# A change to a kernel

A Trainium2 kernel in Tile. Each change is traced through the code before it is run; then its result is given, and at the end why.

## The inputs

From the reference program:

~~~python
D_MODEL = 1024
BATCH = 1
SEQ = 256
DEPTH = 1
SB_HEADS = 8
SB_HEAD_DIM = 64
SB_WIDTH = SB_HEADS * SB_HEAD_DIM
SB_BLOCK = 128
GLA_HEADS = 4
GLA_DK = 64
GLA_DV = 128
GLA_KW = GLA_HEADS * GLA_DK
GLA_VW = GLA_HEADS * GLA_DV
GLA_RANK = 16
GLA_TAU = 16.0
GLA_CHUNK = 64
D_FF = 2816
CONV_WIDTH = 3
EPS = 1e-6
IN_SIZES = (SB_WIDTH, SB_WIDTH, SB_WIDTH,
            GLA_KW, GLA_KW, GLA_VW, GLA_VW,
            GLA_RANK,
            D_MODEL, D_MODEL)
IN_TOTAL = sum(IN_SIZES)
D_POOL = D_MODEL // 2
POOL_WINDOWS = (2, 4, 8, 16)
N_POOL_GROUPS = len(POOL_WINDOWS)
POOL_GROUP_DIM = D_POOL // N_POOL_GROUPS
V_HEAD_DIM = 64
N_HEADS = (D_MODEL // 2) // V_HEAD_DIM
D_ATTN = N_HEADS * V_HEAD_DIM
D_MIX = D_POOL + D_ATTN
QK_NOPE_DIM = 64
QK_ROPE_DIM = 32
QK_DIM = QK_NOPE_DIM + QK_ROPE_DIM
Q_LORA_RANK = D_MODEL // 4
KV_LORA_RANK = D_MODEL // 8
ROPE_THETA = 10000.0
Q_BLOCK = 128
D_IN_PROJ = D_POOL + Q_LORA_RANK + KV_LORA_RANK + QK_ROPE_DIM
N_EXPERTS = 32
def setup_inputs(seed=0):
    out = dict(first_inputs(seed))
    for name, value in second_inputs(seed + 1).items():
        if name != "x":
            out[name + "_2"] = value
    return out
def setup_inputs(seed=0):
    import zlib
    import numpy as np
    out = dict(_drawn_inputs(seed))
    spreads = {}
    factors = {'b_gate': 2.955, 'conv_b': 3.005, 'b_gate_up_2': 8.0, 'b_down_2': 8.0, 'b_router_2': 3.091}
    for name, (base, spread) in spreads.items():
        noise = np.random.default_rng([zlib.crc32(name.encode()), seed]).standard_normal(out[name].shape)
        drawn = base * np.exp(spread * noise) if base else spread * noise
        out[name] = __import__('jax').numpy.asarray(drawn.astype(out[name].dtype))
    for name, factor in factors.items():
        out[name] = (out[name] * factor).astype(out[name].dtype)
    return out
~~~

## The kernel

This version passes the check below. Parts that the changes do not touch are left out, as marked.

~~~python
from contextlib import ExitStack
import numpy as np
import concourse.bass as bass
import concourse.tile as tile
from concourse import mybir
F32 = mybir.dt.float32
F32R = mybir.dt.float32r
BF16 = mybir.dt.bfloat16
I32 = mybir.dt.int32
U32 = mybir.dt.uint32
AF = mybir.ActivationFunctionType
OP = mybir.AluOpType
AX = mybir.AxisListType
PSUM = bass.MemoryType.PSUM
PE = mybir.EngineType.PE
P = 128
T = 256
D = 1024
DC = 8
# ... lines 20 to 42 left out
NVEC = _n
CST = {}
_n = 0
for _name, _w in (("suf", 128), ("ugla", 128), ("sbmask", 128), ("glamask", 128),
                  ("rope", 8)):
    CST[_name] = (_n, _n + _w)
    _n += _w
NCST = _n
CS1 = {}
_n = 0
for _name, _w in (("mlamask", 128), ("invcnt", 64), ("ksel", 64)):
    CS1[_name] = (_n, _n + _w)
    _n += _w
NCS1 = _n
CS2 = {}
_n = 0
for _name, _w in (("ident", 128), ("uex", 128), ("iota", 256), ("iota32", 32), ("pow2", 32), ("sel", 32), ("selb", 64),
                 ("swap", 32)):
    CS2[_name] = (_n, _n + _w)
    _n += _w
NCS2 = _n
TWO_PI = 6.283185307179586
MAGIC = 12582912.0
PI_LO = 3.1415925
TWO_PI_PARTS = (6.28125, 0.0019350051879882812, 3.0199159795074593e-07)
W_IN_ORDER = (("gqk", 1536), ("gv", 2048), ("sbq", 0), ("sbk", 512), ("sbv", 1024), ("gr", 2560),
              ("gs0", 3088), ("gs1", 3600), ("gg0", 4112), ("gg1", 4624))
def constants():
    i = np.arange(P)
    c, c1 = (np.zeros((P, n), np.float32) for n in (NCST, NCS1))
    def put(name, v):
        (a, b), m = (CST[name], c) if name in CST else (CS1[name], c1)
        m[:, a:b] = v
    put("suf", np.where(i[:, None] >= i[None, :], -1.0, 0.0))
    same = (i[:, None] // 64) == (i[None, :] // 64)
    put("ugla", np.where(same & (i[:, None] <= i[None, :]), 1.0 / 16.0, 0.0))
    put("sbmask", np.where(i[:, None] < i[None, :], 0.0, NEG))
    put("mlamask", np.where(i[None, :] <= i[:, None], 0.0, NEG))
    put("glamask", np.where(same & (i[:, None] <= i[None, :]), 1.0, 0.0))
    t = np.arange(16)
    put("invcnt", np.concatenate([1.0 / np.minimum(t + 1, w) for w in (2, 4, 8, 16)])[None, :])
    r = np.zeros((P, 8), np.float32)
    half = 16
    inv = (np.float32(10000.0) ** (-np.arange(half, dtype=np.float32) / np.float32(half))).astype(np.float32)
    for p in range(P):
        j = p % 32
        r[p, 0] = inv[j % 16]
        cos = (p // 32) % 2 == 0
        r[p, 1] = -1.0 if cos else 0.0
        r[p, 2] = np.float32(np.pi / 2) if cos else 0.0
        r[p, 3] = 0.0 if cos else (-1.0 if j < 16 else 1.0)
    put("rope", r)
    put("ksel", np.where((i[:, None] < 64) & (i[:, None] % 32 == np.arange(64)[None, :] % 32), 1.0, 0.0))
    d = np.zeros((P, NCS2), np.float32)
    for name, v in (("ident", np.eye(P)), ("uex", np.where(i[:, None] < i[None, :], 1.0, 0.0)),
                    ("iota", (np.arange(4 * CAP) + 1)[None, :]), ("iota32", np.arange(32)[None, :]),
                    ("sel", np.where(i[:, None] % 32 == np.arange(32)[None, :], 1.0, 0.0)),
                    ("selb", np.where((i[:, None] % 32 == np.arange(64)[None, :] % 32) &
                                      (i[:, None] // 32 % 2 == np.arange(64)[None, :] // 32), 1.0, 0.0)),
                    ("swap", ((np.arange(32) >= HOT_FROM) & (np.arange(32) <= HOT_TO))[None, :]),
                    ("pow2", 2.0 ** (np.arange(32) % 16)[None, :])):
        a, b = CS2[name]
        d[:, a:b] = v
    return c, c1, d
def layout(inp):
    a = {k: np.asarray(v) for k, v in inp.items()}
    o = {}
    o["xT"] = a["x"][0].T.reshape(DC, P, T).transpose(1, 0, 2)
    col = lambda v: np.asarray(v).reshape(-1, P).T
    vec = np.zeros((P, NVEC), np.float32)
    for name, v in (("norm_mix", a["norm_mix_g"]), ("b_gate", a["b_gate"]), ("gla_norm", a["gla_norm_g"]),
                    ("norm_ffn", a["norm_ffn_g"]), ("conv_w", a["conv_w"]), ("conv_b", a["conv_b"]),
                    ("norm_final", a["norm_final_g"]), ("attn_norm", a["g_attn_norm_2"]),
                    ("b_pool", a["b_pool_2"]), ("pool_scale", a["pool_scale_2"]), ("q_a", a["g_q_a_2"]),
                    ("kv_a", a["g_kv_a_2"]), ("out_pool", a["g_out_pool_2"]), ("out_attn", a["g_out_attn_2"])):
        s, e = VEC[name]
        vec[:, s:e] = col(v)
    o["vecs"] = vec
    o["cst"], o["cst1"], o["cst2"] = constants()
    w = a["w_in"][0]
# ... lines 123 to 128 stand in the diff
    o["wout"] = np.stack([kp(a["w_out"][0][:, s:s + 512]) for s in (0, 512)])
    wf = a["w_ffn_in"][0]
    o["wfi"] = np.stack([kp(np.concatenate([wf[:, b:b + 128] for b in
                                            (256 * j, 2816 + 256 * j, 256 * j + 128, 2944 + 256 * j)], 1))
                         for j in range(11)])
    o["wfo"] = kp(a["w_ffn_out"][0])
    w2 = a["w_in_2"][0]
    kr = w2[:, 896:928]
    o["win2"] = np.stack([kp(np.concatenate([w2[:, 512:896]] + [kr, kr[:, 16:], kr[:, :16]] * 2, 1)), kp(w2[:, :512])])
    wq = a["w_q_b_2"][0].reshape(256, 8, 96)
    o["wq"] = kp(np.concatenate([wq, wq[:, :, 80:96], wq[:, :, 64:80]], 2).reshape(256, 1024))
    wkv = a["w_kv_b_2"][0].reshape(128, 8, 128)
    o["wkv"] = np.concatenate([wkv[:, :, :64].reshape(128, 512), wkv[:, :, 64:].reshape(128, 512)], 1)
    o["wpool"] = a["w_pool_2"][0].transpose(1, 0, 2)
    o["pos"] = a["positions_2"]
    o["wo2"] = kp(a["w_out_2"][0])
    o["gf2"] = np.concatenate([col(a["g_ffn_norm_2"]), col(a["g_final_2"])], 1)
    o["wr"] = kp(a["w_router_2"][0])
    o["br"] = a["b_router_2"]
    wgu = a["w_gate_up_2"][0].reshape(NE, 2, 4, P, 2, D)
    wdn = a["w_down_2"][0].reshape(NE, 1, 2, 4, P, D)
    o["wexp"] = np.concatenate([wgu.transpose(0, 4, 1, 3, 2, 5).reshape(NE, 4, P, 4096),
                                wdn.transpose(0, 1, 2, 4, 3, 5).reshape(NE, 2, P, 4096)], 1)
    o["wexp"][NE - 1, 4:6] = wdn[NE - 1, 0].reshape(2, 4, P, 2, 512).transpose(3, 2, 0, 1, 4).reshape(2, P, 4096)
    o["bgu"] = np.concatenate([a["b_gate_up_2"][0].reshape(NE, 2, 2, 512).transpose(2, 0, 1, 3).reshape(64, 1024)] * 2, 0)
    o["bdn"] = a["b_down_2"][0]
    return {k: np.ascontiguousarray(v) for k, v in o.items()}
def build(nc, tc, a, out, dump=lambda name, ap: None, upto=99):
    ctx = ExitStack()
    mm = nc.tensor.matmul
    act = nc.scalar.activation
    vtt = nc.vector.tensor_tensor
    vts = nc.vector.tensor_scalar
    stt = nc.vector.scalar_tensor_tensor
    with ctx:
        enter = ctx.enter_context
        enter(tc.manual_schedule(engines={PE, mybir.EngineType.SP}))
        cp = enter(tc.tile_pool(name="cp", bufs=1))
        ring = [enter(tc.tile_pool(name="ra", bufs=RING_A))] * RING_A
        rx = enter(tc.tile_pool(name="rx", bufs=RING_X))
        aux = enter(tc.tile_pool(name="aux", bufs=4, space=PSUM))
        front = ExitStack()
        fenter = front.enter_context
        mmp = fenter(tc.tile_pool(name="mm", bufs=4, space=PSUM))
        hls = [fenter(tc.tile_pool(name="hl", side="right", bufs=2))] * 2
        fc = fenter(tc.tile_pool(name="fc", side="right", bufs=1))
        rs = fenter(tc.tile_pool(name="rs", side="right", bufs=1))
        phase = ExitStack()
        ctx.push(phase)
        def table(name, after=None):
            phase.close()
            with tc.issue_after(after.ins) if after else ExitStack():
                pre = tc.keep_in_program_order(nc.scalar.preload_act_table_set(name))
            phase.enter_context(tc.issue_after(pre.ins if hasattr(pre, "ins") else pre))
        LNEXP = "natural_log_exp_and_others"
        table(LNEXP)
        def load(pool, name, shape, ap, rows=P):
            t = pool.tile(shape, F32, name=name)
            nc.sync.dma_start(out=t if rows == P else t[0:rows, :], in_=ap)
            return t
        def ring_tile():
            ring.append(ring.pop(0))
            return ring[-1].tile([P, 4096], F32, name="w")
        def wload(ap, n=4096):
            t = ring_tile()
            nc.sync.dma_start(out=t[:, :n], in_=ap)
            return t
        who, who_at = {}, []
        def eload(i, t=None, cuts=(0, 4096)):
            if t is None:
                t = ring_tile()
            src = a["wexp"][i // 6, i % 6]
            if HOT_FROM <= i // 6 <= HOT_TO:
                if i // 6 not in who:
                    who.clear()
                    who[i // 6] = nc.values_load(who_at[0][0:1, i // 6:i // 6 + 1], engines=[mybir.EngineType.SP],
                                                 min_val=0, max_val=NE - 1)
                src = a["wexp"][bass.ds(who[i // 6], 1), i % 6].rearrange("o p n -> (o p) n")
            for p, q in zip(cuts, cuts[1:]):
                nc.sync.dma_start(out=t[:, p:q], in_=src[:, p:q])
            return t
        def bank(pool, name):
            return pool.tile([P, 512], F32, name=name)
        xs = ExitStack()
        hl0 = hls[0]
        hls.append(xs.enter_context(tc.tile_pool(name="hx", side="right", bufs=1)))
        def hl_tiles(shape, name=""):
            hls.append(hls.pop(0))
            return [hls[-1].tile(shape, F32R, name=name + n) for n in ("hi", "lo")]
        xhl = rx.tile([P, 4096], F32, name="w")
        halves = [xhl[:, i * 2048:(i + 1) * 2048].rearrange("p (k t) -> p k t", k=DC).bitcast(F32R) for i in range(2)]
        xsq = rx.tile([P, 4096], F32, name="w")
        xT, sq = (xsq[:, i * 2048:(i + 1) * 2048].rearrange("p (k t) -> p k t", k=DC) for i in range(2))
        vecs = load(fc, "vecs", [P, NVEC], a["vecs"])
# ... lines 223 to 230 stand in the diff
        def vec(name, j=0, n=1):
            s = VEC[name][0]
            return vecs[:, s + j:s + j + n]
        def const(name):
            (s, e), t = (CST[name], cst) if name in CST else (CS1[name], cst1)
            return t[:, s:e]
        def const2(name):
            s, e = CS2[name]
            return cst2[:, s:e]
        ident = const2("ident")
        ones = cp.tile([P, P], F32, name="ones")
        nc.vector.memset(ones, 1.0)
        def rstd(ps, n, name, y=None):
            u = rs.tile([P, T], F32, name="rs_u")
            l = rs.tile([P, T], F32, name="rs_l")
            if y is None:
                y = rs.tile([P, T], F32, name=name)
            vts(u, ps, 1.0 / n, EPS, op0=OP.mult, op1=OP.add)
            act(l, u, AF.Ln)
            act(y, l, AF.Exp, scale=-0.5)
            vtt(l, y, y, op=OP.mult)
            vtt(l, l, u, op=OP.mult)
            vts(l, l, -0.5, 1.5, op0=OP.mult, op1=OP.add)
            vtt(y, y, l, op=OP.mult)
            return y
        def split(src, n, name=""):
            hi, lo = hl_tiles([P, n], name)
            act(hi, src, AF.Copy)
            vtt(lo, src, hi[:].bitcast(F32), op=OP.subtract)
            return hi, lo
        def split3(src, k, n):
            hi, lo = hl_tiles([P, 1024])
            hv = hi[:].rearrange("p (k n) -> p k n", k=k)
            lv = lo[:].rearrange("p (k n) -> p k n", k=k)
            act(hv, src, AF.Copy)
            vtt(lv, src, hv.bitcast(F32), op=OP.subtract)
            return hv, lv
        def unit_b(ps, hv, lv, xh, xl, nk, k0=0, k1=None, start=True):
            ks = range(k0, nk if k1 is None else k1)
            for k in ks:
                mm(ps, hv[:, k, :], xh[:, k, :], start=start and k == 0, stop=False, skip_group_check=True)
# ... lines 272 to 287 stand in the diff
                    unit_b(ps[:, u * T:(u + 1) * T], hv, lv, xh, xl, nk, 0, nk - late, u == 0)
                    if u == 1:
                        for i, (h_, l_) in enumerate((early, (hv, lv))):
                            unit_b(ps[:, i * T:(i + 1) * T], h_, l_, xh, xl, nk, nk - late)
                        yield
                        evac(0, ps)
                    continue
                for k0, k1 in ((0, cut), (cut, nk)) if u == 0 and cut else ((0, nk),):
                    unit_b(ps[:, (u % 2) * T:(u % 2 + 1) * T], hv[:, :, o:o + 128], lv[:, :, o:o + 128],
                           xh, xl, nk, k0, k1)
                if u % 2 == 1:
                    evac(u // 2, ps)
                yield
        def tile_a(w, xh, xl, evac):
            wv = w[:].rearrange("p (k n) -> p k n", k=DC)
            ps = [bank(mmp, "mm") for _ in range(2)]
            for u in range(4):
                hv, lv = split3(wv[:, 2 * u:2 * u + 2, :], 2, 512)
                for part in range(3):
                    for kk in range(2):
                        k = 2 * u + kk
                        for tt in range(2):
                            lhs = (xh, xl, xh)[part][:, k, tt * 128:(tt + 1) * 128]
                            mm(ps[tt], lhs, (hv, hv, lv)[part][:, kk, :], start=u == 0 and part == 0 and kk == 0,
                               stop=u == 3 and part == 2 and kk == 1)
                yield
            for tt in range(2):
                evac(tt, ps[tt])
        def run(gen):
            for _ in gen:
                pass
        def fill(gens, n):
            for _ in range(n):
                while gens:
                    try:
                        next(gens[0])
                        break
                    except StopIteration:
                        gens.pop(0)
        def colsum(sq, nk, ps, start=True, stop=True):
# ... lines 328 to 340 stand in the diff
        cst = load(ap1, "cst", [P, NCST], a["cst"])
        nones = ap1.tile([P, P], F32R, name="nones")
        suf = ap1.tile([P, P], F32R, name="suf")
        act(nones, ones, AF.Copy, scale=-1.0)
        nc.vector.tensor_copy(suf, const("suf"))
        wga = load(ap1, "wga", [P, DC, 16], a["wga"])
        wau = ap1.tile([17, 256], F32, name="wau")
        nc.sync.dma_start(out=wau[0:16, :], in_=a["wau"])
        nc.sync.dma_start(out=wau[16:17, :], in_=a["bal"])
        def s2():
            return ap1.tile([P, 512], F32, name="s2", bufs=3)
        wt = {}
        for j, (name, _) in enumerate(W_IN_ORDER):
            wt[name] = (lambda j=j: wload(a["win"][j].rearrange("p k n -> p (k n)")))
        gqk = ap1.tile([P, 4, T], F32, name="gqk")
        gq, gk = gqk[:, 0:2, :], gqk[:, 2:4, :]
        vv = ap1.tile([P, 4, 512], F32, name="vv")
        gv, sbv = vv[:, 0:2, :], vv[:, 2:4, :]
        qk = ap1.tile([P, 8, T], F32, name="qk")
        sbq, sbk = qk[:, 0:4, :], qk[:, 4:8, :]
        gr = ap1.tile([P, 4, T], F32, name="gr")
        gates = ap1.tile([P, 16, T], F32, name="gates")
        r0 = rs.tile([P, T], F32, name="r")
        rcol = fc.tile([P, 2], F32, name="rcol")
        r0b = r0[:].unsqueeze(1).to_broadcast([P, 2, T])
        def ev_cols(dst, scale=None):
            def f(j, ps):
                o, i = dst[:, 2 * j:2 * j + 2, :], ps[:].rearrange("p (a t) -> p a t", a=2)
                if scale is None:
                    vtt(o, i, r0b, op=OP.mult)
                else:
                    stt(o, i, scale, r0b, op0=OP.mult, op1=OP.mult)
            return f
        def ev_gqk(j, ps):
            ev_cols((gq, gk)[j], (0.125, None)[j])(0, ps)
        def ev_rows(dst):
            def f(tt, ps):
                act(dst[:, tt, :], ps, AF.Copy, scale=rcol[:, tt:tt + 1])
# ... lines 379 to 392 stand in the diff
        gaps = bank(aux, "aux")
        unit_b(gaps[:16, :T], wgs[0], wgs[1], xh, xl, DC)
        gaT = ap1.tile([17, T], F32, name="gaT")
        nc.vector.memset(gaT, 1.0)
        vtt(gaT[0:16, :], gaps[:16, :T], r0[0:16, :], op=OP.mult)
        rps = bank(aux, "aux")
        for tt in range(2):
            mm(rps[:, tt:tt + 1], r0[0:1, tt * 128:(tt + 1) * 128], ones[0:1, 0:1], start=True, stop=True)
        nc.vector.tensor_copy(rcol, rps[:, 0:2])
        run(head)
        fillers = [
            later(lambda: tile_a(wt["gv"](), xh, xl, ev_rows(gv))),
            later(lambda: tile_b(wt["sbq"](), DC, xh, xl, ev_cols(sbq, 0.125))),
            later(lambda: tile_b(wt["sbk"](), DC, xh, xl, ev_cols(sbk))),
            later(lambda: tile_a(wt["sbv"](), xh, xl, ev_rows(sbv))),
            later(lambda: tile_b(wt["gr"](), DC, xh, xl, ev_cols(gr))),
            later(lambda: tile_b(wt["gs0"](), DC, xh, xl, ev_cols(gates[:, 0:4, :]))),
            later(lambda: tile_b(wt["gs1"](), DC, xh, xl, ev_cols(gates[:, 4:8, :]))),
            later(lambda: tile_b(wt["gg0"](), DC, xh, xl, ev_cols(gates[:, 8:12, :]))),
            later(lambda: tile_b(wt["gg1"](), DC, xh, xl, ev_cols(gates[:, 12:16, :]))),
        ]
        aps = bank(aux, "aux")
        for tt in range(2):
            o = aps[:, tt * 256:(tt + 1) * 256]
            mm(o, gaT[:, tt * 128:(tt + 1) * 128], wau, start=True, stop=True)
        t1 = s2()
        ls = ap1.tile([P, 2, 256], F32, name="ls")
        act(t1, aps, AF.Abs)
        act(t1, t1, AF.Exp, scale=-1.0)
        act(t1, t1, AF.Ln, bias=1.0)
        stt(ls[:].rearrange("p a b -> p (a b)"), aps, 0.0, t1, op0=OP.min, op1=OP.subtract)
        fill(fillers, 2)
        cum = bank(aux, "aux")
        cumv = cum[:].rearrange("p (f t) -> p f t", f=2)
        for f in range(2):
            for tt in range(2):
                mm(cumv[:, f, tt * 128:(tt + 1) * 128], ls[:, tt, f * 128:(f + 1) * 128], const("ugla"),
                   start=True, stop=True)
        cums = ap1.tile([P, 2, 4, 64], F32, name="ls")
        cumf = cums[:].rearrange("p f n s -> p (f n s)")
        nc.scalar.copy(cumf, cum)
        e1 = s2()
        qdki = ap1.tile([P, 4, T], F32, name="qdki")
        qd, ki = qdki[:, 0:2, :], qdki[:, 2:4, :]
        ke = ap1.tile([P, 2, T], F32, name="ke")
        fl = lambda t: (t if isinstance(t, bass.AP) else t[:]).rearrange("p k t -> p (k t)")
        dec = ap1.tile([P, 2, 4], F32, name="dec")
        act(e1, cumf, AF.Exp)
        vtt(fl(qd), fl(gq), e1, op=OP.mult)
        e2 = s2()
        act(e2, cumf, AF.Exp, scale=-1.0)
        vtt(fl(ki), fl(gk), e2, op=OP.mult)
        act(dec, cums[:, :, :, 63], AF.Exp)
        df = s2()
        vtt(df[:].rearrange("p (f n s) -> p f n s", f=2, n=4), cums[:, :, :, 63:64].to_broadcast([P, 2, 4, 64]), cums, op=OP.subtract)
        e3 = s2()
        act(e3, df, AF.Exp)
        vtt(fl(ke), fl(gk), e3, op=OP.mult)
        fill(fillers, 2)
        gm = ap1.tile([P, 1, 128], I32, name="gm")
        nc.vector.tensor_copy(gm[:, 0, :], const("glamask"))
        attT = ap1.tile([P, 2, 4, 128], F32, name="attT")
        nc.gpsimd.memset(attT, 0.0)
        kps = bank(aux, "aux")
        for tt in range(2):
            for f in range(2):
                nc.tensor.transpose(kps[:, (tt * 2 + f) * 128:(tt * 2 + f + 1) * 128],
                                    ke[:, f, tt * 128:(tt + 1) * 128], ident)
        aT = [bank(aux, "aux") for _ in range(2)]
        for hh in range(2):
            for tt in range(2):
                for par in range(2):
                    rows = slice(par * 64, par * 64 + 64)
                    mm(aT[par][:, (hh * 2 + tt) * 128:(hh * 2 + tt + 1) * 128],
                       ki[rows, hh, tt * 128:(tt + 1) * 128], qd[rows, hh, tt * 128:(tt + 1) * 128],
                       start=True, stop=True)
        ket = ap1.tile([P, 2, 2, 128], F32, name="ls")
        nc.scalar.copy(ket[:].rearrange("p a b c -> p (a b c)"), kps)
        for par in range(2):
            nc.vector.copy_predicated(attT[:, par, :, :], gm[:].to_broadcast([P, 4, 128]),
# ... lines 473 to 492 left out
        og = [bank(aux, "aux") for _ in range(2)]
# ... lines 494 to 509 left out
        for par in range(2):
            nc.vector.tensor_copy(og_s[:, par, :, :].rearrange("p a t -> p (a t)"), og[par])
            act(gsq[:, par, :], og_s[:, par, :, :].rearrange("p a t -> p (a t)"), AF.Square)
        dump("og", og_s)
        fill(fillers, 2)
        gst = [bank(aux, "aux") for _ in range(2)]
        for par in range(2):
            mm(gst[par], ones, gsq[:, par, :], start=True, stop=True)
# ... lines 518 to 531 left out
        def sb_z(p):
            zz = [bank(aux, "aux") for _ in range(2)]
            rows = [slice(64 * i, 64 * i + 64) for i in range(2)]
            for i, r in enumerate(rows):
                mm(zz[i][:, 0:256], sbk[r, p, 0:128], sbq[r, p, :], start=True, stop=False, skip_group_check=True)
            for i, r in enumerate(rows):
# ... lines 538 to 555 left out
        def sb_c(z, parts):
            for i, sp in enumerate(parts):
# ... lines 558 to 568 left out
        def sb():
            for p in range(4):
                zz = sb_z(p)
                yield
                ww = [sb_c(*v) for v in zz]
                yield
                o = bank(mmp, "mm")
# ... lines 576 to 579 left out
                yield
# ... lines 581 to 594 left out
        for i, _ in enumerate(sb()):
# ... lines 596 to 603 left out
        wv = [w[:].rearrange("p (k n) -> p k n", k=4) for w in wb]
        def branch_split(c2):
            return [split3(v[:, :, c2 * 256:(c2 + 1) * 256], 4, 256) for v in wv[::-1]][::-1]
# ... lines 607 to 632 left out
        for c2 in range(4):
# ... lines 634 to 636 left out
            pb = [bank(mmp, "mm") for _ in range(2)]
            for b, (xa, xb) in reversed(list(enumerate(((sh, sl), (gh, glo))))):
# ... lines 639 to 651 left out
        fg = sq
        st = bank(aux, "aux")
        x1 = xT
        xq = tp.tile([P, 2, T], F32, name="t1")
        def ev_out(t0):
            def f(j, ps):
                c = 4 * t0 + 2 * j
                stt(x1[:, c:c + 2, :].rearrange("p k t -> p (k t)"), ps, 0.5,
                    xT[:, c:c + 2, :].rearrange("p k t -> p (k t)"), op0=OP.mult, op1=OP.add)
                q = tp.tile([P, 2, T], F32, name="t3")
                act(q, x1[:, c:c + 2, :], AF.Square)
# ... lines 663 to 674 left out
        for j in range(2):
            run(tile_b(wload(a["wout"][j].rearrange("p k n -> p (k n)")), DC, yh, yl, ev_out(j), late=0 if j else 2))
        dump("x1", x1)
        def ffn_split(w, i, done=()):
            v = w[:].rearrange("p (k n) -> p k n", k=DC)
            return tuple(zip(*[*done, *[split3(v[:, :, (2 * i + s) * 128:(2 * i + s + 1) * 128], DC, 128)
# ... lines 681 to 683 left out
        ahead = split3(wf0[:].rearrange("p (k n) -> p k n", k=DC)[:, :, 256:384], DC, 128)
        ps0 = bank(mmp, "mm")
        for i in range(2):
            unit_b(ps0[:, i * T:(i + 1) * T], first[0][i], first[1][i], fh, flo, DC, 0, 6, i == 0)
        colsum(xq, 2, st[:, :T])
        table(LNEXP)
        rf = rstd(st[:, :T], D, "r")
# ... lines 691 to 694 left out
        acc = [bank(aux, "aux") for _ in range(4)]
# ... lines 696 to 699 left out
        def ffn_pair(j, hv, lv):
            ps = bank(mmp, "mm") if j else ps0
            for i in range(2):
                unit_b(ps[:, i * T:(i + 1) * T], hv[i], lv[i], fh, flo, DC, 0 if j else 6)
# ... lines 704 to 718 left out
        def ffn_out(k, hv, lv, cs=range(8), first=False, last=False):
            hi, lo = actq[k]
            for c in cs:
                o = acc[c // 2][:, (c % 2) * T:(c % 2 + 1) * T]
                w1 = hv[:, c * 128:(c + 1) * 128]
                w2 = lv[:, c * 128:(c + 1) * 128]
# ... lines 725 to 729 left out
        for j in range(11):
# ... lines 731 to 737 left out
            for i in range(2):
                hv, lv = first if j + i == 0 else ffn_split(w, i, () if j else [ahead])
                ffn_pair(2 * j + i, hv, lv)
# ... lines 741 to 768 left out
        for c2 in range(4):
            q = tp.tile([P, 2, 2, T], F32, name="nsq", bufs=2)
            for i in range(2):
                c = 2 * c2 + i
                nc.gpsimd.tensor_tensor(q[:, 0, i, :], X[:, c, :], X[:, c, :], op=OP.mult)
                act(q[:, 1, i, :], X[:, c, :], AF.Square, scale=vec("norm_final", c))
# ... lines 775 to 781 left out
        def norms():
            st = bank(mmp, "mm")
            for i, q_ in enumerate(sums):
                mm(st[:, (i % 2) * T:(i % 2 + 1) * T], ones, q_, start=i == 0, stop=i >= 6, skip_group_check=True)
# ... lines 786 to 789 left out
            vts(u12[:, 0, :], st[:, 0:T], 1.0 / D, EPS, op0=OP.mult, op1=OP.add)
            vts(l12[:, 0, :], u12[:, 0, :], EPS, None, op0=OP.mult)
            stt(u12[:, 1, :], st[:, T:2 * T], 1.0 / D, l12[:, 0, :], op0=OP.mult, op1=OP.add)
# ... lines 793 to 809 left out
        head = tile_b(w2s[0], DC, vh, vl, ev_qkv, cut=6)
        next(head)
# ... lines 812 to 827 left out
        run(head)
# ... lines 829 to 832 left out
        ufill = [tile_b(w2s[1], DC, vh, vl, ev_u)]
        fill(ufill, 1)
        q2 = b3.tile([P, 3, T], F32, name="diff")
        act(q2, qkl, AF.Square)
        st2 = bank(mmp, "mm")
        colsum(q2, 2, st2[:, 0:T])
        mm(st2[:, T:2 * T], ones, q2[:, 2, :], start=True, stop=True)
# ... lines 840 to 854 left out
        ps = bank(mmp, "mm")
# ... lines 856 to 864 left out
        for p in range(4):
            ps = bank(mmp, "mm")
# ... lines 867 to 873 left out
        for p in range(2):
            ps = bank(mmp, "mm")
# ... lines 876 to 881 left out
        for tt in range(2):
            ps = bank(mmp, "mm")
# ... lines 884 to 905 left out
        def pool_mix():
            for p in range(2):
                ps = bank(mmp, "mm")
# ... lines 909 to 915 left out
                act(q3[:, 2 * p:2 * p + 2, :], yp[:, 2 * p:2 * p + 2, :], AF.Square)
            nc.gpsimd.tensor_tensor(q3[:, 0:2, :], q3[:, 0:2, :], q3[:, 2:4, :], op=OP.add)
            dump("yp", yp)
            yield
            ps = bank(mmp, "mm")
            colsum(q3, 2, ps[:, 0:T])
# ... lines 922 to 927 left out
            yield
# ... lines 929 to 931 left out
        def mla_s(h):
            s_ = bank(mmp, "mm")
# ... lines 934 to 951 left out
        def mla_t(h, pr):
            ps = bank(mmp, "mm")
# ... lines 954 to 958 left out
        def mla_o(p, pts):
            ops = bank(mmp, "mm")
# ... lines 961 to 966 left out
            act(q3[:, p, :], ops[:, 0:T], AF.Square)
# ... lines 968 to 971 left out
        def heads():
            prs, pts = {}, {}
            for i in range(8 + 4):
                if i < 8:
                    prs[i] = mla_s(i)
                    prs_done[0] = i == 7
                    yield
                if 0 <= i - 2 < 8:
                    pts[i - 2] = mla_t(i - 2, prs.pop(i - 2))
                    yield
                if i >= 4 and i % 2 == 0:
                    mla_o((i - 4) // 2, [pts.pop(i - 4), pts.pop(i - 3)])
                    yield
        yb = [[bank(aux, "aux") for _ in range(2)] for _ in range(2)]
        def out_part(half, ys, first):
            for k in range(4):
                kc = 4 * half + k
                hi, lo = split(wo2[half][:, k * 1024:(k + 1) * 1024], 1024)
                for tt in range(2):
# ... lines 991 to 996 left out
                    yield
        def residual():
            for tt in range(2):
# ... lines 1000 to 1002 left out
                yield
# ... lines 1004 to 1007 left out
        next(pm_)
        for step, _ in enumerate(hd):
            if step == 1:
                next(pm_)
                next(res)
            if step == 3:
                next(res)
# ... lines 1015 to 1030 left out
        ya = [[bank(aux, "aux") for _ in range(2)] for _ in range(2)]
        nc.gpsimd.tensor_tensor(q3[:, 0:2, :], q3[:, 0:2, :], q3[:, 2:4, :], op=OP.add)
        op1 = out_part(1, ya, True)
        for _ in range(3):
            next(op1)
        sta = bank(mmp, "mm")
        for tt in range(2):
            for c in range(2):
                mm(sta[:, tt:tt + 1], q3[:, c, tt * 128:(tt + 1) * 128], ones[:, 0:1], start=c == 0, stop=c == 1)
# ... lines 1040 to 1046 left out
        for tt in range(2):
            for nh in range(2):
                n_ = slice(nh * 512, (nh + 1) * 512)
                stt(x2m[:, tt, n_], ya[tt][nh], rt_[:, tt:tt + 1], x2[:, tt, n_], op0=OP.mult, op1=OP.add)
                act(q3[:, 2 * tt:2 * tt + 2, :].rearrange("p a t -> p (a t)"), x2m[:, tt, n_], AF.Square,
# ... lines 1052 to 1070 left out
        vtt(tr_l, rm, rm, op=OP.mult)
        vtt(tr_l, tr_l, tr_u, op=OP.mult)
        vts(tr_l, tr_l, -0.5, 1.5, op0=OP.mult, op1=OP.add)
        vtt(rm, rm, tr_l, op=OP.mult)
        hT = mo.tile([P, 2, DC, 128], F32, name="xl")
# ... lines 1076 to 1084 left out
        y = [[bank(aux, "aux") for _ in range(2)] for _ in range(2)]
# ... lines 1086 to 1119 left out
        xn = [mo.tile([P, 2, D], F32R, name=n) for n in ("xh", "xl")]
        for tt in range(2):
            act(xn[0][:, tt, :], x2m[:, tt, :], AF.Copy, scale=rm[:, tt:tt + 1])
        ps = bank(pgu, "g")
        uex = const2("uex")
        mm(ps[:, 0:64], uex, M[:].rearrange("p a e -> p (a e)"), start=True, stop=False, skip_group_check=True)
        mm(ps[:, 32:64], ones, M[:, 0, :], start=False, stop=True, skip_group_check=True)
# ... lines 1127 to 1129 left out
        for tt in range(2):
            mm(tot[:, 0:32], ones, M[:, tt, :], start=tt == 0, stop=tt == 1)
# ... lines 1132 to 1135 left out
        def onehots(es, scale, name, block=0, pool=None, ts=nc.gpsimd.tensor_scalar, pos=None):
            pos = placed if pos is None else pos
            t = (pool or wk).tile([P, 2, len(es) * CAP], F32 if scale else F32R, name=name)
            for i, e in enumerate(es):
# ... lines 1140 to 1156 left out
        after = made[0].ins
        first_ps = [bank(pg, "tr") for _ in range(2)]
# ... lines 1159 to 1175 left out
        after = rows_lo(0).ins
        for b in range(2):
            first_gather(1, 0, b)
        after = rows_lo(1).ins
# ... lines 1180 to 1195 left out
        vtt(og, oh, flat8(g4), op=OP.mult)
# ... lines 1197 to 1241 left out
        def gather(xg, oh, n, part):
            per = 512 // n
            ps = bank(pg, "tr")
            for j in range(per):
                c = part * per + j
# ... lines 1247 to 1249 left out
            cs_ = slice(part * per, (part + 1) * per)
            vtt(xg[:, cs_, :], ps[:].rearrange("p (a b) -> p a b", a=per),
                gf2[:, cs_].unsqueeze(2).to_broadcast([P, per, n]), op=OP.mult)
# ... lines 1253 to 1261 left out
        def hidden(e, xg, wg, wu, um, late=False, own=False, between=None):
            gu = [bank(pgu, "g"), bank(pgu, "u")]
            pick = first_pick if late else picked(const2("selb").rearrange("p (a e) -> p a e", a=2)[:, :, e:e + 1] if own else selb[:, :, e:e + 1])
            for i, ws in enumerate((wg, wu)):
                if i and between:
                    between()
                if not late:
                    mm(gu[i], pick, bgu[:, i, :], start=True, stop=False, skip_group_check=True)
                for k in range(DC):
                    if late and k == DC - 1:
                        mm(gu[i], pick, bgu[:, i, :], start=False, stop=False, skip_group_check=True)
                    for hf in range(2):
                        mm(gu[i][hf * 64:hf * 64 + 64, :], xg[:, k, :],
                           ws[k // 4][:, (k % 4) * D + hf * 512:(k % 4) * D + (hf + 1) * 512],
                           start=late and k == 0, stop=k == DC - 1, skip_group_check=True)
# ... lines 1277 to 1311 left out
        def over_hidden(e, wg, wu, room, block, own=False, between=None):
            xg_ = room[:, 0:512].rearrange("p (k n) -> p k n", k=DC)
            gather(xg_, onehots([e], None, "oh1", block, pos=pos if own else None), CAP, 0)
            hidden(e, xg_, wg, wu, room[:, 512:1024], own=own, between=between)
# ... lines 1316 to 1355 left out
        for e in range(NE - 2):
            while len(wexp) < 6 * e + 6:
                wexp.append(eload(len(wexp)))
            wg, wu, wd = (wexp[6 * e + 2 * i:6 * e + 2 * i + 2] for i in range(3))
# ... lines 1360 to 1363 left out
            hidden(e, xg[:, :, odd * CAP:(odd + 1) * CAP], wg, wu, um,
                   late=e == 0)
# ... lines 1366 to 1371 left out
            if e and not odd:
# ... lines 1373 to 1377 left out
                if e == HOT:
                    over_hidden(e, wg, wu, rooms["ds"], 1)
# ... lines 1380 to 1420 left out
        _, rest = nc.values_load_multi_w_load_instructions(word[:, 6:7], min_val=0, max_val=262143)
# ... lines 1422 to 1430 left out
        for nh in range(2):
            ps = bank(pg, "tr")
            for j in range(4):
                mm(ps[:, j * 128:(j + 1) * 128], ones, diag[:, 4 * nh + j, :], start=True, stop=True)
            nc.scalar.copy(gfin[:, nh * 512:(nh + 1) * 512], ps)
        atq = turn(um)
        ps = down(atp, wdp)
# ... lines 1438 to 1440 left out
        def final(before):
# ... lines 1442 to 1444 left out
            for tt in range(2):
                c = slice(tt, tt + 1)
                before(tt, 0)
                act(junk, y[tt][0], AF.Square, accum_out=ss[:, tt, 0:1])
# ... lines 1449 to 1451 left out
                act(junk, y[tt][1], AF.Square, accum_out=ss[:, tt, 1:2])
# ... lines 1453 to 1465 left out
        wx = [ring_tile() for _ in range(2)]
# ... lines 1467 to 1487 left out
~~~

## The check

Each version is built for the chip and then run in the instruction-level simulator with its race detector on. The run must end, and the outputs must be finite and agree with the reference within bounds. A version can fail by a data race, a semaphore race, a deadlock, NaN or inf, wrong values, a read of memory that it has not written, or a refusal by the build. The simulator fills memory that was never written with NaN and refuses most reads of bytes that still belong to an earlier tile. Tile gives a tile its slot at its first write; tiles of one tag take their slots in the order in which the code first writes them, while other ready work may be reordered; a deadlock over slots is found when the kernel is built.

## Change 1, to the kernel above

~~~diff
--- before.py
+++ after.py
@@ -123,6 +123,7 @@
     kp = lambda m: m.reshape(-1, P, m.shape[-1]).transpose(1, 0, 2)
     o["wga"] = kp(w[:, 3072:3088])
     o["win"] = np.stack([kp(w[:, s:s + 512]) for _, s in W_IN_ORDER])
+    o["win"][0] = o["win"][0].reshape(P, DC, 4, 128).transpose(0, 2, 1, 3).reshape(P, DC, 512)
     o["wau"] = a["w_alpha_up"][0]
     o["bal"] = a["b_alpha"]
     o["wbr"] = np.stack([kp(a["w_branch_sb"][0]), kp(a["w_branch_gla"][0])])
@@ -223,8 +224,9 @@
         for c in range(2):
             nc.sync.dma_start(out=xT[:, 4 * c:4 * c + 4, :], in_=a["xT"][:, 4 * c:4 * c + 4, :])
         w0 = ring_tile()
-        for p, q in ((0, 128), (128, 256), (256, 512)):
-            nc.sync.dma_start(out=w0[:].rearrange("p (k n) -> p k n", k=DC)[:, :, p:q], in_=a["win"][0, :, :, p:q])
+        win0 = a["win"][0].rearrange("p k n -> p (k n)")
+        for p, q in ((0, 1024), (1024, 2048), (2048, 4096)):
+            nc.sync.dma_start(out=w0[:, p:q], in_=win0[:, p:q])
         cst2 = load(cp, "cst2", [P, NCS2], a["cst2"])
         gf2 = load(cp, "gf2", [P, 2 * DC], a["gf2"])
         cst1 = load(fc, "cst1", [P, NCS1], a["cst1"])
@@ -272,16 +274,27 @@
                 mm(ps, hv[:, k, :], xl[:, k, :], start=False, stop=False, skip_group_check=True)
             for k in ks:
                 mm(ps, lv[:, k, :], xh[:, k, :], start=False, stop=k == nk - 1, skip_group_check=True)
-        def tile_b(w, nk, xh, xl, evac, units=4, late=0, cut=0):
+        def tile_b(w, nk, xh, xl, evac, units=4, late=0, cut=0, by_unit=False, ahead=None):
             wv = w[:, :nk * units * 128].rearrange("p (k n) -> p k n", k=nk)
+            wu = w[:].rearrange("p (u k n) -> p u k n", u=4, k=DC) if by_unit else None
             per = 1024 // (nk * 128)
             ps = None
             hv = lv = None
             for u in range(units):
                 if u % per == 0:
-                    hv, lv = split3(wv[:, :, u * 128:(u + per) * 128], nk, per * 128)
+                    if u == 0 and ahead:
+                        hv, lv = ahead
+                    else:
+                        hv, lv = split3(wu[:, u, :, :] if by_unit else wv[:, :, u * 128:(u + per) * 128], nk, per * 128)
                 if u % 2 == 0:
                     ps = bank(mmp, "mm")
+                if u == 0 and ahead:
+                    for i, (w_, x_) in enumerate(((hv, xh), (hv, xl), (lv, xh))):
+                        for k in range(nk):
+                            mm(ps[:, 0:T], w_[:, k, :], x_[:, k, :], start=i + k == 0, stop=i == 2 and k == nk - 1,
+                               skip_group_check=True)
+                    yield
+                    continue
                 o = (u % per) * 128
                 if late and u < 2:
                     early = (hv, lv) if u == 0 else early
@@ -328,13 +341,15 @@
             for k in range(nk):
                 mm(ps, ones, sq[:, k, :], start=start and k == 0, stop=stop and k == nk - 1, skip_group_check=True)
         xh, xl = halves
-        for h in range(2):
-            nc.gpsimd.tensor_tensor(sq[:, 2 * h:2 * h + 2, :], xT[:, 2 * h:2 * h + 2, :], xT[:, 2 * h:2 * h + 2, :], op=OP.mult)
-        for c in range(DC):
+        def x_split(c):
             act(xh[:, c, :], xT[:, c, :], AF.Copy, scale=vec("norm_mix", c))
             stt(xl[:, c, :], xT[:, c, :], vec("norm_mix", c), xh[:, c, :].bitcast(F32), op0=OP.mult, op1=OP.subtract)
+        for c in range(4):
+            x_split(c)
+        w0hl = split3(w0[:].rearrange("p (u k n) -> p u k n", u=4, k=DC)[:, 0, :, :], DC, 128)
+        for c in range(4, DC):
+            x_split(c)
         st = bank(aux, "aux")
-        colsum(sq, 4, st[:, :T], stop=False)
         ats = ExitStack()
         ap1 = ats.enter_context(tc.tile_pool(name="ap1", side="right", bufs=1))
         tp = ats.enter_context(tc.tile_pool(name="tp", side="right", bufs=2))
@@ -379,14 +394,15 @@
             return f
         def later(f):
             yield from f()
-        head = tile_b(w0, DC, xh, xl, ev_gqk)
+        head = tile_b(w0, DC, xh, xl, ev_gqk, by_unit=True, ahead=w0hl)
         next(head)
-        act(sq[:, 4:8, :], xT[:, 4:8, :], AF.Square)
-        vtt(sq[:, 4:6, :], sq[:, 4:6, :], sq[:, 6:8, :], op=OP.add)
-        for k in (4, 5):
-            mm(st[:, :T], ones, sq[:, k, :], start=False, stop=k == 5, skip_group_check=True)
+        next(head)
+        for h in range(2):
+            act(sq[:, 4 * h:4 * h + 4, :], xT[:, 4 * h:4 * h + 4, :], AF.Square)
+            vtt(sq[:, 4 * h:4 * h + 2, :], sq[:, 4 * h:4 * h + 2, :], sq[:, 4 * h + 2:4 * h + 4, :], op=OP.add)
+        for k in (0, 1, 4, 5):
+            mm(st[:, :T], ones, sq[:, k, :], start=k == 0, stop=k == 5, skip_group_check=True)
         rstd(st[:, :T], D, "r", r0)
-        next(head)
         wgs = tuple(ap1.tile([P, DC, 16], F32R, name=n) for n in ("wgh", "wgl"))
         act(wgs[0], wga, AF.Copy)
         vtt(wgs[1], wga, wgs[0][:].bitcast(F32), op=OP.subtract)
~~~

### Trace

1. The hunks, in order.
 - `layout`: `o["win"][0]` goes from (k, n) order to (u, k, n) order inside each partition row.
 - `w0` load: three flat column ranges, 1024, 1024 and 2048 floats, in the ring tag "w".
 - `tile_b`: new arguments `by_unit` and `ahead`; unit 0 takes ready-made `hi`/`lo` tiles, writes `ps[:, 0:T]` in a "mm" bank, yields and continues.
 - x section: `x_split` for c 0 to 7, with `w0hl = split3(...)` after c = 3; the two gpsimd squares and `colsum(sq, 4, ...)` are removed.
 - head section: two `next(head)` calls now stand before the squares, the four sum matmuls into `st` and `rstd(..., r0)`; the later `next(head)` is removed.

2. Does the host layout match the load? The reshape gives (128, 8, 4, 128), the transpose (128, 4, 8, 128), and the final reshape copies into (128, 8, 512). Flat position is u*1024 + k*128 + n. The device view `"p (u k n) -> p u k n"` with u=4, k=8 gives n=128, the same formula. For u=3, k=7, n=127 it gives 3072+896+127 = 4095, the last element. The three DMAs cover 0:1024, 1024:2048 and 2048:4096 with no gap. Unit 0 lies wholly in the first one. The other reader of row 0 would be `wt["gqk"]`, which the printed filler list does not call. This place holds.

3. Do the `hi`/`lo` slots still rotate correctly? `hls` starts as [hl, hl, hx]. The split for `w0hl` pops and uses hl, as the old unit 0 split did, since `x_split` takes no tile. Units 1, 2 and 3 then use hl, hx and hl. Unit 3 returns to the first hl slot, whose readers, the unit 0 matmuls, were issued earlier in PE order. There is one split per unit as before, so the count does not change.

4. Is unit 0's new matmul group right? The pairs are (hv, xh), (hv, xl) and (lv, xh), with k = 0..7. `start=i + k == 0` is true only at i=0, k=0; `stop` only at i=2, k=7. That is 24 matmuls, 256 output columns, 1024 bytes of a 2 KiB bank. For u=1, `per` is 1024/(8*128) = 1, so `o` = 0, and `unit_b` writes `ps[:, T:2T]` with start at k=0. By the Trainium skill's page on PSUM that `first_mm` clears the bank's bits but not its data. Unit 0's sum is complete by then, so nothing is added to it afterwards. Operands are F32R in SBUF and output is PSUM, so these operands suit TensorE.

5. Is the sum of squares complete? For h=0, chunks 0..3 are squared, and chunks 2, 3 are added onto 0, 1. For h=1, chunks 6, 7 are added onto 4, 5. The matmuls take k = 0, 1, 4, 5, start at 0 and stop at 5. All eight chunks are counted once. Chunks 0 to 3 of `sq` are now written by `act` before their first read. `ones` was set by memset earlier. `st` is written only by these four matmuls before `rstd` reads it.

6. What does each `next(head)` issue? First call: `u = 0`, `ps = bank(mmp, "mm")`, the 24 matmuls, then the new `yield`. Second call: resumes at `continue`, goes to u = 1, splits `wu[:, 1, :, :]`, runs `unit_b`, and then meets `if u % 2 == 1: evac(u // 2, ps)` before the next `yield`. So the evacuation of bank 0 belongs to the second call.

7. What does that evacuation read? `evac` is `ev_gqk`; with j=0 it calls `ev_cols(gq, 0.125)(0, ps)`, which issues `stt(o, i, scale, r0b, op0=OP.mult, op1=OP.mult)`. `r0b` is `r0[:].unsqueeze(1).to_broadcast([P, 2, T])`, a view of `r0 = rs.tile([P, T], F32, name="r")`.

8. Who has written `r0` by then? The lines between its tile() call and `head` are printed: `rcol`, the `r0b` view, `ev_cols`, `ev_gqk`, `ev_rows`, `later`. None writes it. Its writer is `rstd(st[:, :T], D, "r", r0)`, whose `act(y, l, AF.Exp, scale=-0.5)` is the first write. In the old text the order was `next(head)`, sums, `rstd`, `next(head)`, so unit 1's evacuation followed the write. In the new text both calls precede it.

9. Could scheduling repair the order? Dependencies are recorded as instructions are traced. The `stt` is traced before any write of `r0`, so no read-after-write edge exists; the later `rstd` write is ordered after the read instead. The `st` sum it needs is itself issued on PE, in program order, after unit 1's matmuls. Thus `r0` has no value on any schedule when `gq` chunks 0 and 1 are formed. It also has no slot, since a slot comes with the first write. This is a real failure, not a possible one.

10. Remaining evacuations: u=3 calls `evac(1, ps)` from `run(head)`, after `rstd`, so `gk` is sound. `gaT` and `rcol` also read `r0` after it. Only `gq` is affected.

11. Weighing: the layout, rotation, accumulation and sum changes close. The premature read of `r0` in the `gq` evacuation is certain and comes first. Its nature is a read of a tile never written, so NaN in `gq` would be only its consequence. The forecast is a failure at that read, with a build refusal of the slotless tile or a NaN report as less likely labels.

Verdict before the run: it reads memory that it has not written, or goes out of bounds (chance of passing: 4 in 100).

### Result

The version read memory that it had not written, or went out of bounds.

~~~text
RuntimeError: Attempt to read data for sbuf tensor r_146 (id: 26) accessed memory that's uninitialized
~~~

## Trying a fix

Steps 6 to 9 found this fault. The tensor `r_146` of the message is most likely `r0`, the `rs` tile named "r": `ev_gqk(0, ps)` reads it through `r0b` in the second `next(head)`, before `rstd` writes it. Unit 1's evacuation must follow `rstd`; its matmuls may stay ahead.

~~~diff
--- before.py
+++ after.py
@@ -309,4 +309,6 @@
                     unit_b(ps[:, (u % 2) * T:(u % 2 + 1) * T], hv[:, :, o:o + 128], lv[:, :, o:o + 128],
                            xh, xl, nk, k0, k1)
+                if u == 1 and ahead:
+                    yield
                 if u % 2 == 1:
                     evac(u // 2, ps)
~~~

The second `next(head)` now stops after unit 1's matmuls. `run(head)` resumes with `evac(0, ps)`, after `rstd` has written `r0`. Only `head` passes `ahead`, so other callers keep their steps, and the sum matmuls keep the place the change gave them. The first "mm" bank stays live longer, but that tag has four slots and `head` needs two. The split rotation is unchanged. A second fault behind the first is the remaining risk, and it looks small. Chance of passing: 91 in 100.

The patched version passed the check.

The run confirms that the read goes once the evacuation waits for `rstd`; the patched version was not run on a chip. The patch cures the fault and keeps both units' matmuls ahead of the sum matmuls. It gives up an early place for `evac(0, ps)`, which now comes in `run(head)`, after `gaT` and `rcol`. A `next(head)` right after `rstd` would bring it forward. No hunk was tested alone.

## Why change 1 failed

The rule comes from the way dependencies are recorded, as step 9 uses it: the write of a value must be traced before the instruction that uses it. A write traced later is ordered after the read and cannot supply it.

Before the change, the same evacuation was protected by the place of the second `next(head)`, which stood after `rstd`.

On a chip the failing version would be harmed, by the code: both chunks of `gq` would be scaled by whatever bytes lie at that address, not by the reciprocal norm.

The trace in hindsight. Steps 6 to 8 decided it: the second `next(head)` reaches the evacuation, and nothing printed writes `r0` before it. Step 9 correctly adds that the later `rstd` cannot be scheduled ahead.

One claim in step 9, "It also has no slot", did not make the build refuse. The message reports a read of an sbuf tensor, so the program was built and the tile had an address. That settles the doubt in step 11 about "a build refusal of the slotless tile", and the NaN label too: the read itself was refused.

Recounted and sound: 24 matmuls for unit 0, 1024 bytes of the bank, last flat index 4095, slot order hl, hl, hx, hl, and eight chunks summed once. The patched version passed with all of these in place, so no second fault was hidden behind the first in this check.

To carry over. When a generator gains a `yield` or its `next()` calls move, list what each call now issues, and check that every tile it reads has its writer traced before that read.
